# A change to a kernel

A Trainium2 kernel in raw Bass. Each change is traced through the code before it is run; then its result is given, and at the end why.

## The inputs

From the reference program:

~~~python
D_MODEL = 1024
BATCH = 1
SEQ = 256
DEPTH = 1
HEAD_DIM = 64
Q_BLOCK = 128
EPS = 1e-6
NEG = -1e30
FORCE_SCORE = 1e4
SB_HEADS = 8
SB_W = SB_HEADS * HEAD_DIM
NSA_HEADS = 8
NSA_GROUPS = 2
NSA_HPG = NSA_HEADS // NSA_GROUPS
NSA_W = NSA_HEADS * HEAD_DIM
NSA_KV_W = NSA_GROUPS * HEAD_DIM
CMP_LEN = 32
CMP_STRIDE = 16
SEL_BLOCK = 64
SEL_TOPN = 4
WINDOW = 256
HGRN_HEADS = 4
HGRN_DK = 128
HGRN_DV = 128
HGRN_K_W = HGRN_HEADS * HGRN_DK
HGRN_V_W = HGRN_HEADS * HGRN_DV
HGRN_CHUNK = 64
N_BRANCH = 3
IN_SPLITS = (SB_W, SB_W, SB_W, NSA_W, 6 * NSA_KV_W, 3 * NSA_HEADS, HGRN_K_W, HGRN_K_W, HGRN_V_W, HGRN_V_W, N_BRANCH * D_MODEL)
IN_WIDTH = sum(IN_SPLITS)
PEER_HEADS = 8
PEER_NKEYS = 128
PEER_EXPERTS = PEER_NKEYS * PEER_NKEYS
PEER_TOPK = 16
PEER_QDIM = 128
PEER_TOK_CHUNK = 128
DEPTH_2 = 2
N_A_LAYERS = DEPTH_2 // 2
N_B_LAYERS = DEPTH_2 - N_A_LAYERS
D_FF = 256 * ((8 * D_MODEL // 3 + 255) // 256)
CONV_WIDTH = 3
N_HEADS = D_MODEL // (2 * HEAD_DIM)
def setup_inputs(seed=0):
    out = dict(first_inputs(seed))
    for name, value in second_inputs(seed + 1).items():
        if name != "x":
            out[name + "_2"] = value
    return out
def setup_inputs(seed=0):
    import zlib
    import numpy as np
    out = dict(_drawn_inputs(seed))
    spreads = {}
    factors = {'norm_mix': 3.025,
     'norm_ffn': 15.169,
     'hgrn_norm': 6.316,
     'g_kv_2': 3.285,
     'g_subln_2': 50.901,
     'nsa_cmp_pe': 5.588}
    for name, (base, spread) in spreads.items():
        noise = np.random.default_rng([zlib.crc32(name.encode()), seed]).standard_normal(out[name].shape)
        drawn = base * np.exp(spread * noise) if base else spread * noise
        out[name] = jnp.asarray(drawn.astype(out[name].dtype))
    for name, factor in factors.items():
        out[name] = (out[name] * factor).astype(out[name].dtype)
    return out
~~~

## The kernel

This version passes the check below. Parts that the changes do not touch are left out, as marked.

~~~python
from contextlib import ExitStack
import concourse.bass as bass
import concourse.mybir as mybir
import numpy as np
F32, F32R = mybir.dt.float32, mybir.dt.float32r
U32 = mybir.dt.uint32
ALU = mybir.AluOpType
ACT = mybir.ActivationFunctionType
AX = mybir.AxisListType
P = 128
T, D = 256, 1024
TT = T // P
# ... lines 13 to 17 left out
SB_W = NSA_W = HG_W = 512
PAIRS = SB_W // P
# ... lines 20 to 22 left out
HG_HEADS = 4
LEVELS = 8
# ... lines 25 to 30 left out
PE_HEADS, PE_K, PE_KEYS = 8, 16, 128
RING, GROUP = 8, 4
DIAGS = 8
LAMBDA_INIT = 0.8 - 0.6 * float(np.exp(-0.3))
DIFF_HEADS = 8
# ... lines 36 to 40 left out
    def add(name, count, pieces=1, words=PANEL, banks=(0, 1)):
# ... lines 42 to 60 left out
        add(name, 1, banks=())
# ... lines 62 to 72 left out
NP = len(PLAN)
FIRST = {}
for _p, _e in enumerate(PLAN):
    FIRST.setdefault(_e[0], _p)
BANK = [e[3] for e in PLAN]
WORDS = [e[2] for e in PLAN]
LANDED = [16 * sum(PLAN[q][1] for q in range(p % SLOTS, p + 1, SLOTS)) for p in range(NP)]
EVAC = [sum(b is not None for b in BANK[:p]) for p in range(NP + 1)]
# ... lines 81 to 101 left out
def build(nc, io):
    ctx = ExitStack()
    with ctx:
        def sb(name, shape, dt=F32):
            return ctx.enter_context(nc.sbuf_tensor(name, shape, dt))
        def sem(name):
            return ctx.enter_context(nc.semaphore(name))
# ... lines 109 to 120 left out
        cols = sb("cols", [P, 256])
# ... lines 122 to 192 left out
        pe_sc = carve(2, PE_HEADS, PE_KEYS)
# ... lines 194 to 205 left out
        pe_q = arena[:, 0:PE_HEADS * T].rearrange("p (h t) -> p h t", h=PE_HEADS)
# ... lines 207 to 222 left out
        PS = ctx.enter_context(nc.psum_tensor("ps", [P, 4, 512], F32))
        ACC = ctx.enter_context(nc.psum_tensor("acc", [P, 4, 512], F32))
# ... lines 225 to 233 left out
        evacuated = sem("evacuated")
# ... lines 235 to 249 left out
        o_hi, o_lo = sem("o_hi"), sem("o_lo")
        n_blk, n_kc, n_kc_ready = sem("n_blk"), sem("n_kc"), sem("n_kc_ready")
        n_staged, n_scored, n_biased, n_max = sem("n_staged"), sem("n_scored"), sem("n_biased"), sem("n_max")
        n_exp, n_scaled, n_turned, n_pt_ready, n_out = sem("n_exp"), sem("n_scaled"), sem("n_turned"), sem("n_pt_ready"), sem("n_out")
        n_chain = sem("n_chain")
        c_shift, c_exp, c_scaled = sem("c_shift"), sem("c_exp"), sem("c_scaled")
        h_silu, h_ones, h_lev, h_chain = sem("h_silu"), sem("h_ones"), sem("h_lev"), sem("h_chain")
        h_scored, h_masked, h_cross, h_out, h_o_ready = sem("h_scored"), sem("h_masked"), sem("h_cross"), sem("h_out"), sem("h_o_ready")
        h_zero = sem("h_zero")
        m_zero, m_added, m_mul = sem("m_zero"), sem("m_added"), sem("m_mul")
        m_hi, m_lo = sem("m_hi"), sem("m_lo")
        pe_scored, pe_sc_ready = sem("pe_scored"), sem("pe_sc_ready")
# ... lines 262 to 272 left out
        def wait(eng, s, value):
            if not isinstance(value, int) or value > 0:
                eng.wait_ge(s, value)
# ... lines 276 to 375 left out
        def _(pool):
# ... lines 377 to 420 left out
            for l in range(1, LEVELS - 1):
# ... lines 422 to 427 left out
            pool.wait_ge(evacuated, EVAC[FIRST["nsa_q"]])
# ... lines 429 to 434 left out
            peeled(pool, PAIRS, stage)
            pool.wait_ge(sb_out, 2 * PAIRS)
            g.memset(vc, 0.0).then_inc(n_kc_ready, 1)
            g.memset(kc, 0.0).then_inc(n_kc_ready, 1)
            pool.wait_ge(evacuated, EVAC[FIRST["hg"]])
            def stage_nsa(i):
                wait(pool, n_scored, 6 * i)
                g.tensor_copy(nq_st, n_q[:, bass.ds(i, 1), :].rearrange("p a t -> p (a t)")).then_inc(n_staged, 1)
            peeled(pool, PAIRS, stage_nsa)
            pool.wait_ge(n_out, 2 * PAIRS)
            pool.wait_ge(o_lo, 2 * PAIRS)
            g.memset(q_lev, 0.0).then_inc(h_zero, 1)
            g.memset(k_lev, 0.0).then_inc(h_zero, 1)
# ... lines 448 to 452 left out
            spread = {"hg": io["hgrn_norm"], "peer": io["norm_ffn"], "final": io["norm_final"].unsqueeze(0),
# ... lines 454 to 456 left out
            gain_free = {"peer": (h_silu, 5), "final": (gain_used, TT), "p0": (x_updated, X_AT["final"]),
# ... lines 458 to 462 left out
            def load_gain(name):
                pool.wait_ge(*gain_free[name])
                src = spread[name]
# ... lines 466 to 472 stand in the diff
                wait(pool, used[w], PE_K * n + GROUP * (r + 1) - RING)
                own = slice(r * GROUP, (r + 1) * GROUP)
                g.tensor_copy(idx_now[:, w, own], pe_idx[:, bass.ds(n * PE_K + r * GROUP, GROUP)]).then_inc(idx_copied, 1)
# ... lines 476 to 498 left out
                norm_tile("final", t)
                norm_tile("f0", t)
# ... lines 501 to 512 stand in the diff
            post("p1")
            norm("kv")
            post("p2")
            norm("attn")
            load_gain("diff")
            pool.wait_ge(evacuated, EVAC[FIRST["o"]])
# ... lines 519 to 525 left out
            with pool.Fori(1, DIFF_HEADS // 2) as i:
                stage_diff(i)
            norm("diff")
            post("pa")
            norm("f3")
            post("p3")
        @block.scalar
        def _(act):
            def split(p, m=0, i=0):
# ... lines 535 to 537 left out
                nc.scalar.activation(hi[s][:, 0:WORDS[p]], raw[s][:, 0:WORDS[p]], ACT.Copy).then_inc(hi_done, 1)
            def evac(p, out, func=ACT.Copy, scale=1.0, in_=None, m=0, i=0):
                act.wait_ge(panel_used, p + m * i + 1)
                nc.scalar.activation(out, bank(BANK[p]) if in_ is None else in_, func, scale=scale).then_inc(evacuated, 1)
# ... lines 542 to 552 left out
            def norm_rows(name):
# ... lines 554 to 557 left out
                nc.scalar.activation(xn[:, 1, :], x[:, 1, :], ACT.Copy, scale=rstd[:, k, 1:2]).then_inc(rows_ready[1], 1)
            def turn(name, out, gain):
                for b in range((SEND[name] - SBASE[name]) // 2):
# ... lines 561 to 563 left out
                    if gain is None:
                        nc.scalar.activation(out[:, 2 * b:2 * b + 2, :], src, ACT.Copy).then_inc(turned_hi, 2)
# ... lines 566 to 573 left out
            nc.scalar.activation(cols[:, :], bank(3)[:, 0:256], ACT.Copy).then_inc(cols_ready, 1)
# ... lines 575 to 587 left out
            def sb_pair(i):
# ... lines 589 to 594 left out
                for a in range(2):
                    act.wait_ge(sb_turned, 2 * i + a + 1)
                    wait(act, sb_out, 2 * i + a - 1)
                    nc.scalar.activation(sb_pt[a].rearrange("p a b -> p (a b)"), bank(6 + a)[:, 0:3 * P], ACT.Copy).then_inc(sb_pt_ready, 1)
                act.wait_ge(sb_out, 2 * i + 2)
                nc.scalar.activation(oh[:, 0, bass.ds(i, 1), :], bank(3)[:, 0:T].rearrange("p (a t) -> p a t", a=1), ACT.Copy).then_inc(o_hi, 1)
            peeled(act, PAIRS, sb_pair)
            act.wait_ge(o_lo, PAIRS)
# ... lines 603 to 609 left out
            for j, (k_, v_) in enumerate(((n_ksel, n_vsel), (n_kwin, n_vwin))):
# ... lines 611 to 614 left out
                nc.scalar.activation(v_, b[:, T:2 * T].rearrange("p (t n) -> p t n", t=TT), ACT.Copy).then_inc(evacuated, 1)
# ... lines 616 to 620 left out
            nc.scalar.activation(kc[:, 0:N_CMP], bank(2)[:, 0:N_CMP], ACT.Copy)
            nc.scalar.activation(vc[0:N_CMP, 0, :], bank(3)[0:N_CMP, 0:HD], ACT.Copy)
            nc.scalar.activation(vc[0:N_CMP, 1, :], bank(4)[0:N_CMP, 0:HD], ACT.Copy).then_inc(n_kc_ready, 1)
            def nsa_exp(h, a):
                for br in range(2):
                    u = 2 * br + a
                    act.wait_ge(n_max, 2 * h + br + 1)
                    for t in range(TT):
                        nc.scalar.activation(n_sc[u][:, t, :], n_sc[u][:, t, :], ACT.Exp, bias=n_mx[:, u, t:t + 1],
                                             accum_out=n_sum[:, u, t:t + 1]).then_inc(n_exp, 1)
                act.wait_ge(c_shift, h + 1)
                nc.scalar.activation(n_scc[:, a], n_scc[:, a], ACT.Exp).then_inc(c_exp, 1)
            def nsa_turned(h, a):
                wait(act, n_out, h - 1)
                for br in range(2):
                    act.wait_ge(n_turned, 3 * h + br + 1)
                    nc.scalar.activation(n_pt[2 * br + a].rearrange("p a b -> p (a b)"), bank(br)[:, 0:3 * P], ACT.Copy).then_inc(n_pt_ready, 1)
                act.wait_ge(n_turned, 3 * h + 3)
                nc.scalar.activation(n_ptc[0:CPAD, a].rearrange("p t s -> p (t s)"), bank(3)[0:CPAD, 0:TT * P], ACT.Copy).then_inc(n_pt_ready, 1)
            def nsa_out(i):
# ... lines 641 to 654 stand in the diff
            h0 = FIRST["hg"]
            flat = lambda v, j: v[:, 2 * j:2 * j + 2, :].rearrange("p a t -> p (a t)")
            for j in range(2):
# ... lines 658 to 662 left out
                nc.scalar.activation(hg_t.rearrange("p a t -> p (a t)"), bank(BANK[h0 + j]), ACT.Copy).then_inc(evacuated, 1)
# ... lines 664 to 670 left out
            for j in range(2):
# ... lines 672 to 676 left out
                nc.scalar.activation(hg_t, b, ACT.Copy).then_inc(evacuated, 1)
            def hg_head(i):
                act.wait_ge(h_scored, i + 1)
                wait(act, h_out, i)
                nc.scalar.activation(a_x, bank(3)[:, 0:P], ACT.Copy).then_inc(h_cross, 1)
                act.wait_ge(h_out, i + 1)
                nc.scalar.activation(hg_o[:, :, bass.ds(i * P, P)], bank(2)[:, 0:2 * P].rearrange("p (t v) -> p t v", t=TT), ACT.Copy).then_inc(h_o_ready, 1)
# ... lines 684 to 695 left out
            for half in range(2):
                act.wait_ge(m_added, 5 + half)
                nc.scalar.activation(xh[:, 4 * half:4 * half + 4, :], m_t[:, 4 * half:4 * half + 4, :], ACT.Copy).then_inc(m_hi, 1)
            for j in range(4):
                split(FIRST["w_out"] + j + 2)
            act.wait_ge(evacuated, EVAC[FIRST["peer_q"]])
            norm_rows("peer")
            turn("peer", xh, "peer")
            p0 = FIRST["peer_q"]
            for j in range(4):
# ... lines 706 to 715 stand in the diff
                                     accum_out=pe_sum[:, bass.ds(n, 1)]).then_inc(exp_done, 1)
            def weights(n):
                act.wait_ge(u_used, PE_K * (n + 1))
# ... lines 719 to 721 left out
                for k in range(PE_K):
                    wait(act, v_used, PE_K * n + k + 1 - DIAGS)
                    nc.scalar.activation(diag[:, k % DIAGS, :], ident[:, :], ACT.Copy, scale=pe_act[:, k:k + 1]).then_inc(diag_ready, 1)
# ... lines 725 to 731 left out
            def ffn(f):
                p0 = FIRST[f"ffn{f}"]
                last = p0 + 3 * FF_STEPS - 1
                def silu(p, m=0, r=0):
                    act.wait_ge(panel_used, p + m * r + 1)
                    act.wait_ge(evacuated, along(EVAC, p, m, r))
                    nc.scalar.activation(ff_s.rearrange("p f t -> p (f t)"), bank(BANK[p]), ACT.Silu).then_inc(evacuated, 1)
                def upper(p, down_done, m=0, r=0):
                    act.wait_ge(evacuated, along(EVAC, p, m, r) + 2)
                    act.wait_ge(panel_used, down_done)
                    nc.scalar.activation(ah[:, :, :], ff_a, ACT.Copy).then_inc(ff_hi, 1)
# ... lines 743 to 758 left out
            def post(name, panels):
                k, after = NIDX[name], dict(POSTS)[name]
                for t in range(TT):
                    act.wait_ge(*((branch_half, [n for n, _ in POSTS].index(name) + 1) if t == 0 else (panel_used, panels)))
                    act.wait_ge(sumsq[1 - t], k + t)
                    nc.scalar.activation(sq_dump, ACC[:, 2 * t:2 * t + 2, :].rearrange("p b n -> p (b n)"), ACT.Square,
                                         accum_out=ss[:, k, t:t + 1]).then_inc(sumsq[t], 1)
                if after is None:
                    return
                k = NIDX[after]
                act.wait_ge(x_updated, X_AT[name] - 1)
                act.wait_ge(sumsq[1], k)
                nc.scalar.activation(sq_dump, x[:, 0, :], ACT.Square, accum_out=ss[:, k, 0:1]).then_inc(sumsq[0], 1)
                act.wait_ge(rstd_ready[0], k + 1)
                nc.scalar.activation(xn[:, 0, :], x[:, 0, :], ACT.Copy, scale=rstd[:, k, 0:1]).then_inc(rows_ready[0], 1)
                turn(after, xh, after)
# ... lines 775 to 779 left out
            def conv(j):
# ... lines 781 to 786 left out
                nc.scalar.activation(yh[:, bass.ds(2 * j, 2), :], cv_z, ACT.Copy).then_inc(cv_hi, 1)
# ... lines 788 to 804 left out
            post("p2", FIRST["q"])
# ... lines 806 to 811 left out
            def diff_exp(h, b):
                for c in range(2):
                    u = 2 * b + c
                    act.wait_ge(df_max, 2 * h + c + 1)
                    for t in range(TT):
                        nc.scalar.activation(df_sc[u][:, t, :], df_sc[u][:, t, :], ACT.Exp, bias=df_mx[:, u, t:t + 1],
                                             accum_out=df_sum[:, u, t:t + 1]).then_inc(df_exp, 1)
            def diff_turned(h, b):
                act.wait_ge(df_turned, h + 1)
                wait(act, df_out, h - 1)
                nc.scalar.activation(df_pt[b].rearrange("p n t -> p (n t)"), bank(b)[:, 0:3 * P], ACT.Copy).then_inc(df_pt_ready, 1)
            def diff_out(h, b):
                act.wait_ge(df_out, h + 1)
# ... lines 825 to 841 stand in the diff
            post("pa", FIRST["ffn3"])
            ffn(3)
            post("p3", NP)
        @block.vector
        def _(dve):
# ... lines 847 to 897 left out
            dve.wait_ge(evacuated, EVAC[FIRST["nsa_kv"] + 1])
            for w in range(2):
                src = n_cmp[:, w, :].rearrange("p (n l) -> p l n", l=CMP_STRIDE)
                for j in range(2):
                    l0 = j * CMP_STRIDE
                    pe_ = cols[:, 96 + l0:96 + l0 + CMP_STRIDE].unsqueeze(2).to_broadcast([P, CMP_STRIDE, N_CMP])
# ... lines 904 to 907 left out
            dve.wait_ge(evacuated, EVAC[FIRST["hg"]])
            SCORE_LINKS, SCALE_LINKS = 6, 8
# ... lines 910 to 916 left out
            def nsa_scores(h, i, a, before):
                then = nsa_links(before)
                wait(dve, n_turned, 3 * h - 3)
                slope = slopes[:, bass.ds(i + 4 * a, 1)]
                for br in range(2):
                    u = 2 * br + a
                    dve.wait_ge(n_scored, 3 * h + br + 1)
                    then(v.scalar_tensor_tensor(out=n_sc[u].rearrange("p t s -> p (t s)"), in0=dist.rearrange("p t s -> p (t s)"),
                                                scalar=slope, in1=bank(4 + 2 * a + br), op0=ALU.mult, op1=ALU.add))
# ... lines 926 to 932 stand in the diff
                v.tensor_tensor(n_scc[:, a], n_scc[:, a], c_mx[:, a, :].unsqueeze(2).to_broadcast([P, TT, CPAD]), ALU.subtract).then_inc(c_shift, 1)
            def nsa_scale(h, i, a, before):
                then = nsa_links(before)
                gate = lambda br: n_gate[:, :, bass.ds(3 * (i + 4 * a) + br, 1)].rearrange("p t o -> p (t o)")
                dve.wait_ge(c_exp, h + 1)
                then(v.tensor_reduce(c_sum[:, a, :], n_scc[:, a], AX.X, ALU.add))
                then(v.reciprocal(c_sum[:, a, :], c_sum[:, a, :]))
                then(v.tensor_tensor(c_sum[:, a, :], c_sum[:, a, :], gate(0), ALU.mult))
                then(v.tensor_tensor(n_scc[:, a], n_scc[:, a], valid_c, ALU.mult))
                v.tensor_tensor(n_scc[:, a], n_scc[:, a], c_sum[:, a, :].unsqueeze(2).to_broadcast([P, TT, CPAD]), ALU.mult).then_inc(c_scaled, 1)
                for br in range(2):
                    u = 2 * br + a
                    dve.wait_ge(n_exp, 4 * h + 2 * br + 2)
                    then(v.reciprocal(n_coef[:, u, :], n_sum[:, u, :]))
                    then(v.tensor_tensor(n_coef[:, u, :], n_coef[:, u, :], gate(1 + br), ALU.mult))
                    for t in range(TT):
                        v.tensor_scalar(n_sc[u][:, t, :], n_sc[u][:, t, :], n_coef[:, u, t:t + 1], None, ALU.mult).then_inc(n_scaled, 1)
            def nsa_out(i):
                dve.wait_ge(o_hi, PAIRS + i + 1)
# ... lines 952 to 968 stand in the diff
            flat = lambda w, j: w[:, 2 * j:2 * j + 2, :].rearrange("p a t -> p (a t)")
            for j in range(2):
                split(h0 + j + 2)
                dve.wait_ge(evacuated, EVAC[h0 + j + 1])
# ... lines 973 to 975 left out
            dve.wait_ge(evacuated, EVAC[h0 + 4])
            v.tensor_scalar(hg_k, hg_f, -1.0, 1.0, ALU.mult, ALU.add).then_inc(h_silu, 1)
            dve.wait_ge(spread_loaded, 16)
            for j in range(2):
                split(h0 + j + 8)
                dve.wait_ge(evacuated, EVAC[h0 + 7 + j])
# ... lines 982 to 986 left out
            def hg_head(i):
# ... lines 988 to 997 left out
                v.tensor_copy(q_lev[:, 0, :], q).then_inc(h_lev, 1)
                v.tensor_copy(k_lev[:, 0, :], k).then_inc(h_lev, 1)
                for l in range(1, LEVELS + 1):
# ... lines 1001 to 1006 left out
                    v.tensor_tensor(qo, half(q, 1), half(f, 1), ALU.mult).then_inc(h_lev, 1)
                    v.tensor_tensor(ko, half(k, 0), half(s, 0), ALU.mult).then_inc(h_lev, 1)
# ... lines 1009 to 1013 left out
                    dve.wait_ge(h_lev, 18 * i + 2 * l + 2)
# ... lines 1015 to 1018 left out
                for t in range(TT):
                    dve.wait_ge(h_scored, i + 1)
                    wait(dve, h_out, i)
                    v.tensor_tensor(a_m[t], ACC[:, 2 * t:2 * t + 2, :].rearrange("p b (l t) -> p (b l) t", t=P), level_mask, ALU.mult).then_inc(h_masked, 1)
            peeled(dve, HG_HEADS, hg_head)
            k = NIDX["hg"]
            heads = lambda w: w.rearrange("p t (h d) -> p (t h) d", d=P)
# ... lines 1026 to 1029 left out
            for t in range(TT):
                own = slice(t * HG_HEADS, (t + 1) * HG_HEADS)
                v.tensor_reduce(ss[:, k, own], sq[:, own, :], AX.X, ALU.add).then_inc(sumsq[t], 1)
            for t in range(TT):
                own = slice(t * HG_HEADS, (t + 1) * HG_HEADS)
# ... lines 1035 to 1039 left out
            def merge(b):
                for half in range(2):
# ... lines 1042 to 1048 left out
                    v.tensor_tensor(m_tmp[half].rearrange("p (b f) t -> p b (f t)", b=2), gm[half].rearrange("p (b f) t -> p b (f t)", b=2),
                                    ACC[:, 2 * half:2 * half + 2, :], ALU.mult).then_inc(m_mul, 1)
# ... lines 1051 to 1057 left out
            for j in range(4):
# ... lines 1059 to 1062 left out
                v.tensor_tensor(xc, xc, bank(BANK[p]).rearrange("p (t n) -> p t n", t=TT), ALU.add).then_inc(evacuated, 1)
            dve.wait_ge(evacuated, EVAC[FIRST["peer_q"]])
            norm_rows("peer")
            turn("peer", xh, xl, "peer")
            dve.wait_ge(turned, XEND["peer"])
            dve.wait_ge(spread_loaded, 16 * 2)
            for t in range(TT):
                dve.wait_ge(rows_ready[t], XIDX["peer"] + 1)
# ... lines 1071 to 1142 left out
                wait(dve, diag_ready, PE_K * n)
                dve.wait_ge(gelu_done, n + 1)
                v.tensor_tensor(pe_act, pe_gate, pe_gelu, ALU.mult).then_inc(act_ready, 1)
# ... lines 1146 to 1158 stand in the diff
            weights(n)
            with dve.Fori(PE_HEADS, UNITS - 1) as n:
                best(n + 1, 1, n + 1 - PE_HEADS)
# ... lines 1162 to 1166 left out
            for t in range(TT):
                dve.wait_ge(v_used, PE_K * PE_HEADS * (t + 1))
                v.tensor_tensor(x[:, t, :], x[:, t, :], ACC[:, 2 * t:2 * t + 2, :].rearrange("p b n -> p (b n)"), ALU.add).then_inc(x_updated, 1)
# ... lines 1170 to 1182 left out
            def ffn(f):
                p0 = FIRST[f"ffn{f}"]
                last = p0 + 3 * FF_STEPS - 1
                def product(p, i, m=0, r=0):
                    dve.wait_ge(evacuated, along(EVAC, p, m, r))
                    dve.wait_ge(panel_used, p + m * r + 1)
                    wait(dve, ff_lo, FF_STEPS * f + i)
                    v.tensor_tensor(ff_a.rearrange("p f t -> p (f t)"), ff_s.rearrange("p f t -> p (f t)"), bank(BANK[p]), ALU.mult)\
                        .then_inc(evacuated, 1)
# ... lines 1192 to 1210 left out
            def post(name):
# ... lines 1212 to 1215 left out
                for t in range(TT):
                    dve.wait_ge(sumsq[t], k + 1)
                    v.tensor_tensor(xn[:, t, :], ACC[:, 2 * t:2 * t + 2, :].rearrange("p b n -> p (b n)"), gb[:, :], ALU.mult).then_inc(gain_used, 1)
# ... lines 1219 to 1234 left out
            def conv(j):
# ... lines 1236 to 1243 left out
                dve.wait_ge(evacuated, along(EVAC, p0 + 2, 3, j))
                dve.wait_ge(panel_used, p0 + 3 * j + 3)
                v.tensor_tensor(cv_u[:, :, CONV_W - 1:], cv_c, bank(BANK[p0 + 2]).rearrange("p (f t) -> p f t", f=2), ALU.mult).then_inc(evacuated, 1)
                dve.wait_ge(evacuated, along(EVAC, p0 + 3, 3, j))
# ... lines 1248 to 1279 left out
            DIFF_SCORE_LINKS, DIFF_MIX_LINKS = 4, 3
# ... lines 1281 to 1287 left out
            def diff_scores(h, b, before):
                then = diff_links(before)
                wait(dve, df_turned, h - 1)
                for c in range(2):
                    u = 2 * b + c
                    dve.wait_ge(df_scored, 2 * h + c + 1)
                    then(v.tensor_tensor(df_sc[u].rearrange("p t s -> p (t s)"), bank(4 + u), causal.rearrange("p t s -> p (t s)"), ALU.add))
                    then(v.tensor_reduce(df_mx[:, u, :], df_sc[u], AX.X, ALU.max))
                    v.tensor_scalar(df_mx[:, u, :], df_mx[:, u, :], -1.0, None, ALU.mult).then_inc(df_max, 1)
            def diff_mix(h, b, before):
                then = diff_links(before)
                p, q = 2 * b, 2 * b + 1
                dve.wait_ge(df_exp, 4 * h + 4)
                then(v.reciprocal(df_r[:, p:q + 1, :], df_sum[:, p:q + 1, :]))
                then(v.tensor_scalar(df_r[:, q, :], df_r[:, q, :], lam, None, ALU.mult))
                v.tensor_scalar(df_sc[p][:, 0, :], df_sc[p][:, 0, :], df_r[:, p, 0:1], None, ALU.mult)
                then(v.tensor_scalar(df_sc[p][:, 1, :], df_sc[p][:, 1, :], df_r[:, p, 1:2], None, ALU.mult))
                for t in range(TT):
# ... lines 1306 to 1321 stand in the diff
            dve.wait_ge(df_o_ready, DIFF_HEADS)
            link(v.tensor_tensor(xn[:, :, :], df_o, df_o, ALU.mult))
            for t in range(TT):
                own = slice(t * DIFF_HEADS, (t + 1) * DIFF_HEADS)
                v.tensor_reduce(ss[:, k, own], heads(xn[:, :, :])[:, own], AX.X, ALU.add).then_inc(sumsq[t], 1)
            dve.wait_ge(spread_loaded, 16 * (SPREAD.index("diff") + 1))
            for t in range(TT):
                own = slice(t * DIFF_HEADS, (t + 1) * DIFF_HEADS)
                o = heads(df_o)[:, own]
                dve.wait_ge(rstd_ready[t], k + 1)
                link(v.tensor_tensor(o, o, rstd[:, k, own].unsqueeze(2).to_broadcast([P, DIFF_HEADS, P]), ALU.mult))
                v.tensor_tensor(o, o, gb[:, 0:P].unsqueeze(1).to_broadcast([P, DIFF_HEADS, P]), ALU.mult).then_inc(rows_ready[t], 1)
# ... lines 1334 to 1336 left out
            post("pa")
            ffn(3)
            post("p3")
        @block.tensor
        def _(pe):
            def mm(out, l, r, first, last):
                return nc.tensor.matmul(out, l, r, start=first, stop=last)
            def begin(p, m=0, i=0):
                pe.wait_ge(lo_done, p + m * i + 1)
                if BANK[p] is not None:
                    wait(pe, evacuated, along(EVAC, p, m, i) - 1)
# ... lines 1348 to 1354 left out
            def feature_tile(p, f, out, kt=KD, rh=xh, rl=xl, stream=None):
                wh, wl = views(p, kt)
                c = slice(f * P, (f + 1) * P)
                for k in range(kt):
                    if stream:
                        pe.wait_ge(turned_lo, SBASE[stream] + k + 1)
# ... lines 1361 to 1368 left out
            def panel_a(p, m=0, i=0, stream=None):
                begin(p, m, i)
                for f in range(2):
                    last = feature_tile(p, f, bank(BANK[p])[:, f * T:(f + 1) * T], stream=None if f else stream)
                last.then_inc(panel_used, 1)
# ... lines 1374 to 1400 left out
            def sb_pair(i):
# ... lines 1402 to 1418 left out
                for a in range(2):
# ... lines 1420 to 1423 left out
                    mm(bank(3)[r, P:T], v_st[:, 1, r], sb_pt[a][:, 2, :], False, True).then_inc(sb_out, 1)
# ... lines 1425 to 1429 left out
            for j in range(2):
# ... lines 1431 to 1434 left out
                for t in range(TT):
                    last = token_tile(p, t, b[:, T + t * P:T + (t + 1) * P], slice(P, 2 * P))
# ... lines 1437 to 1440 left out
            pe.wait_ge(o_lo, PAIRS)
            for g in range(2):
                r = slice(g * HD, (g + 1) * HD)
                for l in range(CMP_LEN):
                    mm(bank(2)[r, 0:N_CMP], wcmp_k[r, l, :], cmp_blk[r, 0, l, :], l == 0, l == CMP_LEN - 1)
                for l in range(CMP_LEN):
                    last = mm(bank(3 + g)[0:N_CMP, 0:HD], cmp_blk[r, 1, l, :], wcmp_v[r, l, :], l == 0, l == CMP_LEN - 1)
            last.then_inc(n_kc, 1)
            pe.wait_ge(n_kc_ready, 3)
            pe.wait_ge(evacuated, EVAC[FIRST["hg"]])
            def nsa_scores(h, i, a):
                pe.wait_ge(n_staged, i + 1)
                r = slice(a * HD, (a + 1) * HD)
                for br, key in enumerate((n_ksel, n_kwin)):
                    wait(pe, n_max, 2 * h - 3 + br)
# ... lines 1456 to 1465 stand in the diff
                last.then_inc(n_scored, 1)
            def nsa_turn(h, a):
                wait(pe, n_pt_ready, 3 * h)
                for br in range(2):
                    pe.wait_ge(n_scaled, 4 * h + 2 * br + 2)
                    for n, (t, s) in enumerate(((0, 0), (1, 0), (1, 1))):
                        last = nc.tensor.transpose(bank(br)[:, n * P:(n + 1) * P], n_sc[2 * br + a][:, t, s * P:(s + 1) * P], ident[:, :])
                    last.then_inc(n_turned, 1)
                pe.wait_ge(c_scaled, h + 1)
                for t in range(TT):
                    last = nc.tensor.transpose(bank(3)[0:CPAD, t * P:(t + 1) * P], n_scc[:, a, t, :], ident[:, :])
                last.then_inc(n_turned, 1)
            def nsa_sum(h, i, a):
                pe.wait_ge(n_pt_ready, 3 * h + 3)
                if a == 0:
                    wait(pe, o_lo, PAIRS + i)
                r = slice(a * HD, (a + 1) * HD)
                for t in range(TT):
                    out = bank(2)[r, t * P:(t + 1) * P]
                    mm(out, vc[0:CPAD, a, :], n_ptc[0:CPAD, a, t, :], True, False)
                    for br, val in enumerate((n_vsel, n_vwin)):
                        pt = n_pt[2 * br + a]
                        for s in range(t + 1):
                            last = mm(out, val[:, s, r], pt[:, t + s, :], False, br == 1 and s == t)
# ... lines 1490 to 1528 stand in the diff
                    pe.wait_ge(h_masked, 2 * i + t + 1)
                    out = bank(2)[:, t * P:(t + 1) * P]
                    for l in range(LEVELS):
                        last = mm(out, a_m[t][:, l, :], hg_i[:, t, bass.ds(i * P, P)], l == 0, l == LEVELS - 1 and t == 0)
                pe.wait_ge(h_cross, i + 1)
                mm(out, a_x, hg_i[:, 0, bass.ds(i * P, P)], False, True).then_inc(h_out, 1)
# ... lines 1535 to 1537 left out
            def merge(b):
                for half in range(2):
                    p = FIRST["merge"] + 3 * half
                    for j in range(2):
                        panel_a(p + j, 6, b)
# ... lines 1543 to 1546 left out
                    for f in range(4):
                        last = feature_tile(p + 2, f, ACC[:, 2 * half + f // 2, (f % 2) * T:(f % 2 + 1) * T], PAIRS, rh, rl)
                    last.then_inc(panel_used, 1)
            peeled(pe, 3, merge)
            pe.wait_ge(m_lo, 2)
# ... lines 1552 to 1567 stand in the diff
                        slot = k % RING
                        pe.wait_ge(diag_ready, PE_K * n + k + 1)
                        pe.wait_ge(v_landed[slot], 16 * (PE_K // RING * n + k // RING + 1))
                        for half in range(2):
                            last = mm(ACC[:, 2 * t + half, :], diag[:, k % DIAGS, :], v_ring[slot][:, half * 512:(half + 1) * 512],
                                      first and k == 0, final and k == PE_K - 1)
                        last.then_inc(v_used, 1)
                n0 = t * PE_HEADS
                expert_sums(n0, first=True)
                with pe.Fori(n0 + 1, n0 + PE_HEADS - 1) as n:
                    expert_sums(n)
                expert_sums(n0 + PE_HEADS - 1, final=True)
# ... lines 1580 to 1639 left out
            def diff_scores(h, b):
                pe.wait_ge(df_staged, 2 * h + 2)
                for c in range(2):
                    u, r = 2 * b + c, slice(c * HD, (c + 1) * HD)
                    wait(pe, df_max, 2 * h - 3 + c)
                    for t in range(TT):
                        last = mm(bank(4 + u)[:, t * T:(t + 1) * T], df_qs[r, b, t * P:(t + 1) * P], df_ks[r, b, :], True, True)
                    last.then_inc(df_scored, 1)
            def diff_turn(h, b):
                pe.wait_ge(df_mixed, 2 * h + 2)
                wait(pe, df_pt_ready, h - 1)
                for n, (t, s) in enumerate(((0, 0), (1, 0), (1, 1))):
                    last = nc.tensor.transpose(bank(b)[:, n * P:(n + 1) * P], df_sc[2 * b][:, t, s * P:(s + 1) * P], ident[:, :])
                last.then_inc(df_turned, 1)
            def diff_values(h, b):
                pe.wait_ge(df_pt_ready, h + 1)
                wait(pe, df_o_ready, h - 1)
                out = bank(2 + b)
                val = lambda s: df_v[:, s, bass.ds(h * P, P)]
                mm(out[:, 0:P], df_pt[b][:, 0, :], val(0), True, True)
                mm(out[:, P:2 * P], df_pt[b][:, 1, :], val(0), True, False)
# ... lines 1661 to 1678 stand in the diff
            turn_after("pa")
            ffn(3)
def kernel(**inputs):
# ... lines 1682 to 1693 left out
~~~

## The check

Each version is built for the chip and then run in the instruction-level simulator with its race detector on. The run must end, and the outputs must be finite and agree with the reference within bounds. A version can fail by a data race, a semaphore race, a deadlock, NaN or inf, wrong values, a read of memory that it has not written, or a refusal by the build. The simulator fills memory that was never written with NaN and refuses most reads of bytes that still belong to an earlier tile.

## Change 1, to the kernel above

~~~diff
--- before.py
+++ after.py
@@ -466,7 +466,7 @@
                 g.dma_start(gb[:, 0:src.shape[1]], src.partition_broadcast(P).rearrange("p a n -> p (a n)")).then_inc(spread_loaded, 16)
             load_gain("peer")
             norm("peer")
-            pool.wait_ge(pe_scored, TT)
+            pool.wait_ge(pe_scored, PE_HEADS // 2 + 1)
             tables_, rings, landed, used = ([io[w].rearrange("a e d -> (a e) d") for w in ("peer_u", "peer_v")], (u_ring, v_ring),
                                             (u_landed, v_landed), (u_used, v_used))
             def gather(w, n, r, count):
@@ -501,12 +501,12 @@
             def post(name):
                 load_gain(name)
                 norm(name)
-            post("p0")
             g.memset(cv_u, 0.0).then_inc(cv_pad, 1)
             table(g.memset(causal, 0.0))
             select(causal, [[P, TT], [-1, T]], 0, 1, ALU.is_ge, NEG)
             for k, nm in enumerate(("lambda_q1_2", "lambda_k1_2", "lambda_q2_2", "lambda_k2_2")):
                 g.dma_start(lam_in[:, k, :], io[nm].partition_broadcast(P).rearrange("p a n -> p (a n)")).then_inc(lam_loaded, 16)
+            post("p0")
             norm("conv")
             post("pc")
             norm("f1")
@@ -641,14 +641,15 @@
                 act.wait_ge(n_out, 2 * i + 2)
                 nc.scalar.activation(oh[:, 1, bass.ds(i, 1), :], bank(2)[:, 0:T].rearrange("p (a t) -> p a t", a=1), ACT.Copy).then_inc(o_hi, 1)
             def nsa_pair(i, more):
-                nsa_exp(2 * i + 1, 1)
-                nsa_turned(2 * i, 0)
                 if not isinstance(i, int) or i > 0:
                     nsa_out(i - 1)
+                for a in range(2):
+                    nsa_turned(2 * i + a, a)
                 if more:
-                    nsa_exp(2 * i + 2, 0)
-                nsa_turned(2 * i + 1, 1)
-            nsa_exp(0, 0)
+                    for a in range(2):
+                        nsa_exp(2 * i + 2 + a, a)
+            for a in range(2):
+                nsa_exp(a, a)
             skewed(act, PAIRS, nsa_pair)
             nsa_out(PAIRS - 1)
             act.wait_ge(o_lo, 2 * PAIRS)
@@ -706,10 +707,11 @@
                 if j < 3:
                     split(p0 + j + 2)
                 evac(p0 + j, pe_q[:, 2 * j:2 * j + 2, :].rearrange("p h t -> p (h t)"))
-            act.wait_ge(pe_scored, 1)
-            for a in range(2):
-                nc.scalar.activation(pe_sc[:, a].rearrange("p h k -> p (h k)"),
-                                     ACC[:, 2 * a:2 * a + 2, :].rearrange("p b n -> p (b n)"), ACT.Copy).then_inc(pe_sc_ready, 1)
+                act.wait_ge(pe_scored, j + 1)
+                own = slice(j % 2 * 2 * P, (j % 2 + 1) * 2 * P)
+                for a in range(2):
+                    nc.scalar.activation(pe_sc[:, a, 2 * j:2 * j + 2, :].rearrange("p h k -> p (h k)"), ACC[:, 2 * a + j // 2, own],
+                                         ACT.Copy).then_inc(pe_sc_ready, 1)
             def best_exp(n):
                 act.wait_ge(best_ready, n + 1)
                 nc.scalar.activation(pe_exp[:, bass.ds(n * PE_K, PE_K)], pe_best, ACT.Exp, bias=pe_nb,
@@ -825,17 +827,16 @@
                 nc.scalar.activation(df_o[:, :, bass.ds(h * P, P)], bank(2 + b)[:, 0:TT * P].rearrange("p (t e) -> p t e", t=TT),
                                      ACT.Copy).then_inc(df_o_ready, 1)
             def diff_pair(i, more):
-                diff_exp(2 * i + 1, 1)
-                diff_turned(2 * i, 0)
-                if not isinstance(i, int) or i > 0:
-                    diff_out(2 * i - 1, 1)
+                for b in range(2):
+                    diff_turned(2 * i + b, b)
                 if more:
-                    diff_exp(2 * i + 2, 0)
-                diff_turned(2 * i + 1, 1)
-                diff_out(2 * i, 0)
-            diff_exp(0, 0)
+                    for b in range(2):
+                        diff_exp(2 * i + 2 + b, b)
+                for b in range(2):
+                    diff_out(2 * i + b, b)
+            for b in range(2):
+                diff_exp(b, b)
             skewed(act, DIFF_HEADS // 2, diff_pair)
-            diff_out(DIFF_HEADS - 1, 1)
             turn("diff", xh, None)
             for j in range(4):
                 split(FIRST["o"] + j + 2)
@@ -926,7 +927,6 @@
                     then(v.tensor_reduce(n_mx[:, u, :], n_sc[u], AX.X, ALU.max))
                     v.tensor_scalar(n_mx[:, u, :], n_mx[:, u, :], -1.0, None, ALU.mult).then_inc(n_max, 1)
                 dve.wait_ge(n_scored, 3 * h + 3)
-                wait(dve, n_pt_ready, 3 * h - 3)
                 then(v.scalar_tensor_tensor(out=n_scc[:, a].rearrange("p t c -> p (t c)"), in0=dist_c.rearrange("p t c -> p (t c)"), scalar=slope,
                                             in1=bank(3)[:, T:T + TT * CPAD], op0=ALU.mult, op1=ALU.add))
                 then(v.tensor_reduce(c_mx[:, a, :], n_scc[:, a], AX.X, ALU.max))
@@ -952,17 +952,17 @@
                 v.tensor_tensor(ol[:, 1, bass.ds(i, 1), :], bank(2)[:, 0:T].rearrange("p (a t) -> p a t", a=1),
                                 oh[:, 1, bass.ds(i, 1), :].bitcast(F32), ALU.subtract).then_inc(o_lo, 1)
             def nsa_pair(i, more):
-                c = SCORE_LINKS + 2 * (SCORE_LINKS + SCALE_LINKS) * i
-                nsa_scores(2 * i + 1, i, 1, c)
-                nsa_scale(2 * i, i, 0, c + SCORE_LINKS)
+                c = 2 * SCORE_LINKS + 2 * (SCORE_LINKS + SCALE_LINKS) * i
+                for a in range(2):
+                    nsa_scale(2 * i + a, i, a, c + a * SCALE_LINKS)
                 if not isinstance(i, int) or i > 0:
                     nsa_out(i - 1)
-                c = c + SCORE_LINKS + SCALE_LINKS
+                c = c + 2 * SCALE_LINKS
                 if more:
-                    nsa_scores(2 * i + 2, i + 1, 0, c)
-                    c = c + SCORE_LINKS
-                nsa_scale(2 * i + 1, i, 1, c)
-            nsa_scores(0, 0, 0, 0)
+                    for a in range(2):
+                        nsa_scores(2 * i + 2 + a, i + 1, a, c + a * SCORE_LINKS)
+            for a in range(2):
+                nsa_scores(a, 0, a, a * SCORE_LINKS)
             skewed(dve, PAIRS, nsa_pair)
             nsa_out(PAIRS - 1)
             h0 = FIRST["hg"]
@@ -1146,13 +1146,14 @@
             dve.wait_ge(pe_sc_ready, 2)
             best(0, 0, 0)
             best(1, 0, 1)
+            dve.wait_ge(pe_sc_ready, PE_HEADS)
             dots(0, 0)
             weights(0)
             with dve.Fori(1, PE_HEADS - 1) as n:
                 best(n + 1, 0, n + 1)
                 dots(n, 0)
                 weights(n)
-            dve.wait_ge(pe_scored, TT)
+            dve.wait_ge(pe_scored, PE_HEADS // 2 + 1)
             n = PE_HEADS - 1
             best(n + 1, 1, 0)
             dots(n, 0)
@@ -1306,16 +1307,16 @@
                     v.scalar_tensor_tensor(out=df_sc[p][:, t, :], in0=df_sc[q][:, t, :], scalar=df_r[:, q, t:t + 1], in1=df_sc[p][:, t, :],
                                            op0=ALU.mult, op1=ALU.add).then_inc(df_mixed, 1)
             def diff_pair(i, more):
-                c = DIFF_SCORE_LINKS + 2 * (DIFF_SCORE_LINKS + DIFF_MIX_LINKS) * i
-                diff_scores(2 * i + 1, 1, c)
-                diff_mix(2 * i, 0, c + DIFF_SCORE_LINKS)
-                c = c + DIFF_SCORE_LINKS + DIFF_MIX_LINKS
+                c = 2 * DIFF_SCORE_LINKS + 2 * (DIFF_SCORE_LINKS + DIFF_MIX_LINKS) * i
+                for b in range(2):
+                    diff_mix(2 * i + b, b, c + b * DIFF_MIX_LINKS)
+                c = c + 2 * DIFF_MIX_LINKS
                 if more:
-                    diff_scores(2 * i + 2, 0, c)
-                    c = c + DIFF_SCORE_LINKS
-                diff_mix(2 * i + 1, 1, c)
+                    for b in range(2):
+                        diff_scores(2 * i + 2 + b, b, c + b * DIFF_SCORE_LINKS)
             dve.wait_ge(tables, N_TABLES + 2)
-            diff_scores(0, 0, 0)
+            for b in range(2):
+                diff_scores(b, b, b * DIFF_SCORE_LINKS)
             skewed(dve, DIFF_HEADS // 2, diff_pair)
             k = NIDX["diff"]
             heads = lambda w: w.rearrange("p t (h e) -> p (t h) e", e=P)
@@ -1456,10 +1457,10 @@
                     for t in range(TT):
                         last = mm(bank(4 + 2 * a + br)[:, t * T:(t + 1) * T], nq_st[r, t * P:(t + 1) * P], key[r, :], True, True)
                     last.then_inc(n_scored, 1)
-            def nsa_cmp_scores(h, a):
+            def nsa_cmp_scores(h, i, a):
                 r = slice(a * HD, (a + 1) * HD)
                 wait(pe, c_shift, h)
-                wait(pe, n_pt_ready, 3 * h - 6)
+                wait(pe, n_pt_ready, 6 * i)
                 for t in range(TT):
                     c = T + t * CPAD
                     last = mm(bank(3)[:, c:c + CPAD], nq_st[r, t * P:(t + 1) * P], kc[r, 0:CPAD], True, True)
@@ -1490,39 +1491,36 @@
                 last.then_inc(n_out, 1)
             def nsa_pair(i, more):
                 if more:
-                    nsa_scores(2 * i + 2, i + 1, 0)
-                if not isinstance(i, int) or i > 0:
-                    nsa_sum(2 * i - 1, i - 1, 1)
+                    for a in range(2):
+                        nsa_scores(2 * i + 2 + a, i + 1, a)
+                for a in range(2):
+                    nsa_turn(2 * i + a, a)
                 if more:
-                    nsa_cmp_scores(2 * i + 2, 0)
-                nsa_turn(2 * i, 0)
+                    nsa_cmp_scores(2 * i + 2, i + 1, 0)
+                for a in range(2):
+                    nsa_sum(2 * i + a, i, a)
                 if more:
-                    nsa_scores(2 * i + 3, i + 1, 1)
-                nsa_sum(2 * i, i, 0)
-                if more:
-                    nsa_cmp_scores(2 * i + 3, 1)
-                nsa_turn(2 * i + 1, 1)
+                    nsa_cmp_scores(2 * i + 3, i + 1, 1)
             for a in range(2):
                 nsa_scores(a, 0, a)
-                nsa_cmp_scores(a, a)
+                nsa_cmp_scores(a, 0, a)
             skewed(pe, PAIRS, nsa_pair)
-            nsa_sum(2 * PAIRS - 1, PAIRS - 1, 1)
             h0 = FIRST["hg"]
             for j in range(4):
                 panel_a(h0 + j)
             for j in range(4, 8):
                 panel_b(h0 + j)
             def hg_head(i):
-                pe.wait_ge(h_lev, 18 * i + 18)
-                wait(pe, h_masked, 2 * i)
-                wait(pe, h_cross, i)
                 if isinstance(i, int):
                     pe.wait_ge(evacuated, EVAC[FIRST["merge"]])
                     pe.wait_ge(o_lo, 2 * PAIRS)
-                for t in range(TT):
-                    for l in range(LEVELS):
+                for l in range(LEVELS):
+                    pe.wait_ge(h_lev, 18 * i + 2 * l + 2)
+                    for t in range(TT):
                         c = slice(t * P, (t + 1) * P)
                         mm(ACC[:, 2 * t + l // 4, (l % 4) * P:(l % 4 + 1) * P], k_lev[:, l, c], q_lev[:, l, c], True, True)
+                pe.wait_ge(h_lev, 18 * i + 18)
+                wait(pe, h_cross, i)
                 mm(bank(3)[:, 0:P], k_x, q_x, True, True).then_inc(h_scored, 1)
                 wait(pe, h_o_ready, i)
                 for t in range(TT):
@@ -1552,16 +1550,23 @@
             for j in range(4):
                 panel_b(FIRST["w_out"] + j)
             turn("peer", xn)
-            for j in range(4):
-                panel_a(FIRST["peer_q"] + j, stream=None if j else "peer")
-            pe.wait_ge(evacuated, EVAC[FIRST["ffn0"]])
-            for t in range(TT):
-                for h in range(PE_HEADS):
+            def peer_scores(out, t, heads):
+                for h in heads:
                     for a in range(2):
                         r = slice(a * HD, (a + 1) * HD)
-                        last = mm((PS if t else ACC)[:, 2 * a + h // 4, (h % 4) * P:(h % 4 + 1) * P], pe_q[r, h, t * P:(t + 1) * P], cols[r, P:2 * P], True, True)
+                        last = mm(out[:, 2 * a + h // 4, (h % 4) * P:(h % 4 + 1) * P], pe_q[r, h, t * P:(t + 1) * P], cols[r, P:2 * P], True, True)
                 last.then_inc(pe_scored, 1)
-            pe.wait_ge(pe_sc_ready, 2)
+            def first_scores(j):
+                pe.wait_ge(evacuated, EVAC[FIRST["peer_q"]] + j + 1)
+                wait(pe, pe_sc_ready, 2 * j)
+                peer_scores(ACC, 0, (2 * j, 2 * j + 1))
+            for j in range(4):
+                panel_a(FIRST["peer_q"] + j, stream=None if j else "peer")
+                if j:
+                    first_scores(j - 1)
+            first_scores(3)
+            peer_scores(PS, 1, range(PE_HEADS))
+            pe.wait_ge(pe_sc_ready, PE_HEADS)
             for t in range(TT):
                 def expert_sums(n, first=False, final=False):
                     for k in range(PE_K):
@@ -1661,18 +1666,15 @@
                 mm(out[:, P:2 * P], df_pt[b][:, 2, :], val(1), False, True).then_inc(df_out, 1)
             def diff_pair(i, more):
                 if more:
-                    diff_scores(2 * i + 2, 0)
-                if not isinstance(i, int) or i > 0:
-                    diff_values(2 * i - 1, 1)
-                diff_turn(2 * i, 0)
-                if more:
-                    diff_scores(2 * i + 3, 1)
-                diff_values(2 * i, 0)
-                diff_turn(2 * i + 1, 1)
-            diff_scores(0, 0)
-            diff_scores(1, 1)
+                    for b in range(2):
+                        diff_scores(2 * i + 2 + b, b)
+                for b in range(2):
+                    diff_turn(2 * i + b, b)
+                for b in range(2):
+                    diff_values(2 * i + b, b)
+            for b in range(2):
+                diff_scores(b, b)
             skewed(pe, DIFF_HEADS // 2, diff_pair)
-            diff_values(DIFF_HEADS - 1, 1)
             turn("diff", df_o)
             pe.wait_ge(turned_lo, SEND["diff"])
             project("o", xh, xl)
~~~

### Trace

1. Hunks in order.
   - Pool waits `pe_scored` at `PE_HEADS // 2 + 1` = 5 before gathers.
   - Pool `post("p0")` moves after the `cv_u` memset, the `causal` table and the lambda loads.
   - ACT NSA pair: `nsa_out(i-1)`, two `nsa_turned`, two `nsa_exp`.
   - ACT peer: `pe_sc` is copied per panel from ACC, 2 increments per j.
   - ACT diff pair is regrouped.
   - DVE `nsa_scores` loses `wait(dve, n_pt_ready, 3 * h - 3)`, and its pair is regrouped (bank 3, `n_scored`, `c_shift`).
   - DVE peer waits: `pe_sc_ready` 8, `pe_scored` 5.
   - DVE diff pair is regrouped with new link bases.
   - PE `nsa_cmp_scores(h, i, a)` waits `n_pt_ready` at 6i, and the NSA pair is regrouped.
   - PE `hg_head` waits per level, and drops the `h_masked` wait.
   - PE peer scores are issued per panel.
   - PE diff pair is regrouped.

2. Peer counts. `first_scores(0..3)` give 4 increments and `peer_scores(PS, 1, ...)` the fifth, so 5 is right in Pool and DVE. ACT adds 2 per j, 8 in all, equal to `PE_HEADS`. For j=1, PE waits `pe_sc_ready` 2 before writing ACC banks 0 and 2 again, so it never writes while ACT reads. For j=2 it writes banks 1 and 3 after 4. ACT reads `2 * a + j // 2` with columns `j % 2 * 256`, matching heads 2j, 2j+1.

3. Could the peer loop deadlock? ACT at j=0 splits panel 2, evacuates panel 0, then waits `pe_scored` 1. PE runs `panel_a(1)` before `first_scores(0)`; panel 1's hi half was split earlier, since iteration j makes panel j+2. ACT at j=1 splits panel 3 after `pe_scored` 1, and PE wants panel 2 next. That progresses. The PS scores overwrite panel banks only after `EVAC[FIRST["peer_q"]] + 4`. `best(0)` and `best(1)` use heads 0 and 1, which the first two increments cover; heads from 2 on follow the wait for 8.

4. HGRN. DVE adds 2 to `h_lev` for level 0 and 2 for each l in 1..8, so level l is complete at 18i+2l+2, with `k_x`, `q_x` at 18i+18. Does the dropped `wait(pe, h_masked, 2 * i)` expose ACC? In head i-1 PE already waited `h_masked` at `2 * i + t + 1` with t=1, which equals 2i for the next head. DVE's mask reads are therefore over. The remaining level writes sit in lines left out.

5. Diff. PE order for i=0: scores(2), scores(3), turn(0), turn(1), values(0), values(1). `df_scored` is raised in head order: prologue 4, then 5, 6 for head 2 and 7, 8 for head 3. DVE waits 2h+c+1, which agrees. `diff_scores(3)` on PE waits `df_max` 3 and 4, both from the prologue heads. ACT's `diff_turned(1)` waits `df_out` 0, and `diff_exp(2)` needs DVE scores(2), which wants `df_turned` 1. `diff_values(2)` waits `df_o_ready` 1, from ACT's `diff_out(0)`. No cycle appears. DVE link bases: prologue 0 and 4, pair 0 starts at 8, mixes 8 and 11, scores 14 and 18, next base 22 = 8+14.

6. NSA link bases: prologue 0 and 6; pair 0 at 12, scales at 12 and 20, scores at 28 and 34, next base 40 = 12+28. These hold.

7. NSA `n_scored`. PE raises it twice in `nsa_scores` and once in `nsa_cmp_scores`. In the prologue the order is scores(0), cmp(0), scores(1), cmp(1), giving 1,2,3 and 4,5,6. DVE's waits 3h+1, 3h+2, 3h+3 match there. For pair 0 the new order is scores(2) → 7, 8; scores(3) → 9, 10; turns; cmp(2) → 11; sums; cmp(3) → 12.

8. DVE head 2 reads bank 3 after `dve.wait_ge(n_scored, 3 * h + 3)`, that is 9. Which increment meets 9? Branch 0 of `nsa_scores(3)`, not cmp(2), which brings 11. Can scores(3) really run first? It waits `n_max` 3 and 4, raised by DVE for head 1 in the prologue, and `n_staged` 2, which Pool grants after `n_scored` 6. So yes, and PE program order puts it first.

9. Does anything else order DVE's head 2 read of `bank(3)[:, T:T + TT * CPAD]` after PE's cmp(2)? PE cmp(2) waits `c_shift` 2 and `n_pt_ready` 6. ACT reaches 6 only after evacuating the transposes of head 1, which follow DVE's `nsa_scale(1)`. DVE goes from `nsa_scale(1)` directly into `nsa_scores(2)` when i=0. Its waits there are `wait(dve, n_turned, 3)`, `n_scored` 7, 8, 9, and its own links. `n_turned` 3 is the end of turn(0), before turn(1) and cmp(2). Nothing closes the order.

10. Did the removed wait matter? `n_pt_ready` 3h-3 = 3 for head 2 would cover only head 0, so it would not have ordered cmp(2) either. Its absence also leaves ACT's `nsa_turned(1)` read of `bank(3)[0:CPAD, 0:TT * P]`, and turn(1)'s transposes into bank 3, beside DVE's read. The Trainium skill (PSUM page) states that two engines on one bank and quadrant at once raise a collision, reads against reads included.

11. Middle trip i=1: the base is 12; scores(4) give 13, 14, scores(5) 15, 16, cmp(4) 17, cmp(5) 18. DVE head 4 waits 15, again met by scores(5). `nsa_out(0)` sits before it on DVE, tied to head 1's sum and not to cmp(4). Last trip i=3 has no `more`, so it adds no fault. Head 3 waits 10, 11, 12: 11 comes from cmp(2) and 12 from cmp(3), so the totals agree and nothing hangs. cmp(3) needs `c_shift` 3, which DVE supplies.

12. Could this be a semaphore race? `n_scored` is raised by PE alone, whose matmuls complete in program order by the skill's TensorE page, so the increment meeting 9 is definite. It is merely the wrong one for the bytes.

13. Pool's moved memset, `causal` table and lambda loads now precede the `load_gain("p0")` wait on `x_updated`. Whether `cv_u` or `causal` overlay live bytes lies in omitted lines.

14. Weighing: the bank 3 read by DVE for head 2 is unordered with PE's write by cmp(2) on every schedule. A late DVE might still get right numbers, yet the detector should see the missing order; stale scores would come after that. The moved Pool work is only possible trouble, and later. A data race on PSUM bank 3 is the forecast.

Verdict before the run: it fails with a data race (chance of passing: 4 in 100).

### Result

The version failed with a data race.

~~~text
PsumBankConflict: PSUM bank conflict (core 0): DVE READ(ps) and the earlier PE WRITE(ps) both use PSUM bank 3, partitions 0-31, and nothing orders them: the earlier instruction is PE instruction #887 and engine DVE is only synchronized with PE instructions through #879.
Prior Instruction I-6255 :  PE Matmult out=[dt.float32@ps_set+1664:[[2048, 16], [1, 128]]] in=[dt.float32@ident_set:[[128, 128], [1, 128]], dt.float32@arena_set+14064:[[16944, 128], [1, 16]]] start_tensor_calc=True stop_tensor_calc=True is_transpose=True tile_size=(128, 32) tile_position=(0, 0)  update:S[n_turned]++1
Current Instruction I-2925 : DVE TensorScalarPtr wait:S[n_scored]>=9 out=[dt.float32@arena_set+14016:[[16944, 128], [1, 32]]] in=[dt.float32@arena_set+2304:[[16944, 128], [1, 32]], dt.float32@slopes_set+1:[[8, 128], [1, 1]], dt.float32@ps_set+1792:[[2048, 128], [1, 32]]] op0=AluOpType.mult reverse0=False op1=AluOpType.add reverse1=False apply_transpose=False is_tensor_scalar_addr=False is_scalar_tensor_tensor=True is_tensor_tensor_scan=False negate_second_output=False  update:S[n_chain]++1
~~~

## Trying a fix

Steps 8 and 9 hold. DVE's wait for `n_scored` 9 is met by branch 0 of `nsa_scores(3)`. Prior #887 is the last transpose of `nsa_turn(1)`, eight past #879, which fits `n_turned` 3. DVE's counts must follow PE's grouped order, prologue included.

~~~diff
--- before.py
+++ after.py
@@ -922,10 +922,10 @@
                 for br in range(2):
                     u = 2 * br + a
-                    dve.wait_ge(n_scored, 3 * h + br + 1)
+                    dve.wait_ge(n_scored, 6 * i + 2 * a + br + 1)
                     then(v.scalar_tensor_tensor(out=n_sc[u].rearrange("p t s -> p (t s)"), in0=dist.rearrange("p t s -> p (t s)"),
                                                 scalar=slope, in1=bank(4 + 2 * a + br), op0=ALU.mult, op1=ALU.add))
                     then(v.tensor_reduce(n_mx[:, u, :], n_sc[u], AX.X, ALU.max))
                     v.tensor_scalar(n_mx[:, u, :], n_mx[:, u, :], -1.0, None, ALU.mult).then_inc(n_max, 1)
-                dve.wait_ge(n_scored, 3 * h + 3)
+                dve.wait_ge(n_scored, 6 * i + 5 + a)
                 then(v.scalar_tensor_tensor(out=n_scc[:, a].rearrange("p t c -> p (t c)"), in0=dist_c.rearrange("p t c -> p (t c)"), scalar=slope,
                                             in1=bank(3)[:, T:T + TT * CPAD], op0=ALU.mult, op1=ALU.add))
@@ -1504,4 +1504,5 @@
             for a in range(2):
                 nsa_scores(a, 0, a)
+            for a in range(2):
                 nsa_cmp_scores(a, 0, a)
             skewed(pe, PAIRS, nsa_pair)
~~~

Head 2 now waits 7, 8, 11 and head 3 waits 9, 10, 12. Count 11 comes after `n_pt_ready` 6, so both turns and ACT's reads of bank 3 precede DVE's read. The prologue becomes 1 to 4, then 5 and 6, and still waits `c_shift` 1 between the compressed scores. No cycle appears. The remaining risk is a hidden second fault: `pe_sc`, `cv_u` or `causal` may overlay live bytes in left-out lines. Chance of passing: 73 in 100.

The patched version passed the check.

The run confirms the recounted waits: the conflict on bank 3 is gone and no second fault showed, though nothing was run on a chip. The patch cures the fault and keeps the change's grouping. In the prologue, DVE's first read of bank 3 now also waits for the tiles of `nsa_scores(1)`. The overlays doubted in the forecast rest on left-out lines; the check found no fault there, but no hunk was tested alone.

## Why change 1 failed

The deciding rule is in the code: a counting wait on `n_scored` orders only the PE work that comes before the increment that meets it. In the passing kernel `nsa_cmp_scores(2)` came after `nsa_scores(2)` and before `nsa_scores(3)`, so 9 was its own increment. A chip would be harmed: DVE can read old scores, and the PSUM page says that two engines on one bank and quadrant at once raise a collision.

The trace in hindsight. One sentence of step 10 is false: the missing wait does not leave `nsa_turn(1)` and ACT's `nsa_turned(1)` beside DVE's read, since for head 2 it asked only for `n_pt_ready` 3, which ends with head 0, and the patched version passes without it. Steps 7 and 8 decided it. Steps 9 and 14 put `nsa_cmp_scores(2)` first as the partner; the message names the transpose of `nsa_turn(1)`, which step 10 had listed, and the cause is the same. The pass of the patched version, which keeps the other hunks, settles for the check the doubts of step 13 on the moved Pool work and of steps 3 and 4 on the peer and HGRN waits. Step 13, and the level writes in step 4, rested on left-out lines.

To carry over. When a change reorders instructions on an engine that raise one shared counting semaphore, recount which increment meets each wait value, and check that it comes after every access that the wait has to order: the writes of what the waiter reads, the last uses of what it overwrites, and in PSUM the other engine's accesses to the same bank and quadrant.
